# A change to a kernel

A Trainium2 kernel in Tile. Each change is traced through the code before it is run; then its result is given, and at the end why.

## The inputs

From the reference program:

~~~python
D_MODEL = 1024
BATCH = 1
SEQ = 1024
DEPTH = 1
D_MIX = D_MODEL
D_A = D_MIX // 2
D_B = D_MIX - D_A
N_HEADS_A = 4
HEAD_DIM_A = D_A // N_HEADS_A
CHUNK = 128
N_GROUPS_B = 4
GROUP_DIM_B = D_B // N_GROUPS_B
D_IN = 3 * D_A + 2 * D_B
EPS = 1e-6
kernel_name = "hybrid_gmlp_fnet_encoder_layer"
_first_inputs = setup_inputs
_narrow_inputs = setup_inputs
_drawn_inputs = setup_inputs
def setup_inputs(seed: int = 0) -> dict:
    key = jax.random.key(seed)
    ks = jax.random.split(key, 16)
    f32 = jnp.float32
    x = jax.random.normal(ks[0], (BATCH, SEQ, D_MODEL), f32)
    pre_g = 1.0 + 0.02 * jax.random.normal(ks[1], (DEPTH, D_MODEL), f32)
    post_g = 1.0 + 0.02 * jax.random.normal(ks[2], (DEPTH, D_MODEL), f32)
    w_in = jax.random.normal(ks[3], (DEPTH, D_MODEL, D_IN), f32) * D_MODEL ** -0.5
    ln_g = 1.0 + 0.02 * jax.random.normal(ks[4], (DEPTH, D_A), f32)
    ln_b = 0.02 * jax.random.normal(ks[5], (DEPTH, D_A), f32)
    w_s = jax.random.normal(ks[6], (DEPTH, N_HEADS_A, CHUNK, CHUNK), f32) * CHUNK ** -0.5
    b_s = 0.02 * jax.random.normal(ks[7], (DEPTH, N_HEADS_A, CHUNK), f32)
    w_f = jax.random.normal(ks[8], (DEPTH, N_GROUPS_B, GROUP_DIM_B, GROUP_DIM_B), f32) * GROUP_DIM_B ** -0.5
    b_f = 0.02 * jax.random.normal(ks[9], (DEPTH, N_GROUPS_B, GROUP_DIM_B), f32)
    w_out = jax.random.normal(ks[10], (DEPTH, D_MIX, D_MODEL), f32) * D_MIX ** -0.5
    return {"x": x, "pre_g": pre_g, "post_g": post_g, "w_in": w_in,
            "ln_g": ln_g, "ln_b": ln_b, "w_s": w_s, "b_s": b_s,
            "w_f": w_f, "b_f": b_f, "w_out": w_out}
def setup_inputs(seed=0):
    import zlib
    import numpy as np
    out = dict(_first_inputs(seed))
    spreads = {}
    factors = {}
    for name, (base, spread) in spreads.items():
        noise = np.random.default_rng([zlib.crc32(name.encode()), seed]).standard_normal(out[name].shape)
        drawn = base * np.exp(spread * noise) if base else spread * noise
        out[name] = __import__('jax').numpy.asarray(drawn.astype(out[name].dtype))
    for name, factor in factors.items():
        out[name] = (out[name] * factor).astype(out[name].dtype)
    return out
def setup_inputs(seed=0):
    out = dict(_narrow_inputs(seed))
    wider = {'post_g': 4.42, 'ln_g': 7.21, 'ln_b': 6.11, 'b_s': 6.78, 'b_f': 4.28}
    for name, times in wider.items():
        mean = out[name].mean()
        out[name] = (mean + times * (out[name] - mean)).astype(out[name].dtype)
    return out
def setup_inputs(seed=0):
    import zlib
    import numpy as np
    out = dict(_drawn_inputs(seed))
    spreads = {}
    factors = {}
    for name, (base, spread) in spreads.items():
        noise = np.random.default_rng([zlib.crc32(name.encode()), seed]).standard_normal(out[name].shape)
        drawn = base * np.exp(spread * noise) if base else spread * noise
        out[name] = __import__('jax').numpy.asarray(drawn.astype(out[name].dtype))
    for name, factor in factors.items():
        out[name] = (out[name] * factor).astype(out[name].dtype)
    return out
~~~

## The kernel

This version passes the check below.

~~~python
from contextlib import ExitStack
import concourse.bass as bass
import concourse.tile as tile
from concourse import mybir
from concourse.masks import make_identity
from concourse._compat import with_exitstack
F32 = mybir.dt.float32
F32R = mybir.dt.float32r
AF = mybir.ActivationFunctionType
ALU = mybir.AluOpType
PE = mybir.EngineType.PE
P = 128
S = 1024
D = 1024
KT = D // P
EPS = 1e-6
WARM = 9
RSQRT2 = 0.7071067811865476
@with_exitstack
def encoder_layer_kernel(
    ctx: ExitStack,
    tc: tile.TileContext,
    xT: bass.AP,
    x: bass.AP,
    w_nat: bass.AP,
    w_fea: bass.AP,
    w_out: bass.AP,
    w_sT: bass.AP,
    w_f: bass.AP,
    vec: bass.AP,
    b_s: bass.AP,
    post_g: bass.AP,
    dft: bass.AP,
    out: bass.AP,
):
    nc = tc.nc
    big = ctx.enter_context(tc.tile_pool(name="big", bufs=1))
    con = ctx.enter_context(tc.tile_pool(name="con", bufs=1))
    sm = ctx.enter_context(tc.tile_pool(name="sm", bufs=4))
    ps = ctx.enter_context(tc.tile_pool(name="ps", bufs=8, space=bass.MemoryType.PSUM))
    NS = 40
    def slot(name, shape=(P, 1024), dt=F32):
        return big.tile(list(shape), dt, tag="S", name=name, bufs=NS)
    def raw_slot(name):
        return big.tile([P, 1024], F32, tag="raw", name=name, bufs=4)
    def bank(name):
        return ps.tile([P, 512], F32, tag="ps", name=name)
    def split(src, hi, lo, hi_on_act=True):
        if hi_on_act:
            nc.scalar.copy(hi, src)
        else:
            nc.vector.tensor_copy(hi, src)
        nc.vector.tensor_tensor(lo, src, hi.bitcast(F32), op=ALU.subtract)
    def mm3(o, lh, ll, rh, rl, start, stop):
        nc.tensor.matmul(o, lh, rh, start=start, stop=False)
        nc.tensor.matmul(o, lh, rl, start=False, stop=False)
        nc.tensor.matmul(o, ll, rh, start=False, stop=stop)
    xr0 = raw_slot("xr0")
    wv0 = raw_slot("wv0")
    vec_sb = con.tile([P, 20], F32, name="vec_sb")
    nc.sync.dma_start(xr0[:, 0:512], xT[0, :, 0:512])
    nc.sync.dma_start(wv0[:, 0:512], w_nat[1, 0])
    nc.gpsimd.dma_start(vec_sb, vec)
    nc.sync.dma_start(xr0[:, 512:1024], xT[0, :, 512:1024])
    pre_g, ln_g, b_f, ln_b = (vec_sb[:, a:b] for a, b in ((0, 8), (8, 12), (12, 16), (16, 20)))
    ones = con.tile([P, P], F32, name="ones")
    nc.vector.memset(ones, 1.0)
    ones_r = con.tile([P, P], F32R, name="ones_r")
    nc.scalar.copy(ones_r, ones)
    expo = con.tile([P, 8], F32, name="expo")
    nc.gpsimd.memset(expo, -0.5)
    eps = con.tile([P, 1], F32, name="eps")
    nc.gpsimd.memset(eps, EPS)
    ident = con.tile([P, P], F32, name="ident")
    make_identity(nc, ident)
    def rsqrt(dst, src):
        nc.gpsimd.tensor_tensor(dst, src, expo[:, 0:src.shape[1]], op=ALU.pow)
    pe_order = tc.manual_schedule(engines={PE})
    ctx.enter_context(pe_order)
    warm = bank("warm")
    for i in range(WARM):
        nc.tensor.matmul(warm[:, 0:P], ones, ones, start=True, stop=True)
    halves = [slice(0, 512), slice(512, 1024)]
    hh, hl, wv = [], [], []
    sq = slot("sq")
    for kt in range(KT):
        if kt == 0:
            xr = xr0
        else:
            xr = raw_slot(f"xr{kt}")
            nc.sync.dma_start(xr, xT[kt])
        if kt % 2 == 0:
            wr = wv0 if kt == 0 else raw_slot(f"wv{kt}")
            wv.append((slot(f"wvh{kt}", (P, 2, 512), F32R), slot(f"wvl{kt}", (P, 2, 512), F32R)))
        wrv = wr.rearrange("p (k n) -> p k n", k=2)[:, kt % 2]
        wh, wl = (t[:, kt % 2] for t in wv[-1])
        if kt > 0:
            nc.sync.dma_start(wrv, w_nat[1, kt])
        h = slot(f"hh{kt}", dt=F32R)
        l = slot(f"hl{kt}", dt=F32R)
        hh.append(h)
        hl.append(l)
        if kt == 0:
            split(wrv, wh, wl, hi_on_act=False)
        for sl in (halves if kt == 0 else [slice(0, 1024)]):
            nc.scalar.activation(h[:, sl], xr[:, sl], AF.Copy, scale=pre_g[:, kt:kt + 1])
            nc.vector.scalar_tensor_tensor(l[:, sl], xr[:, sl], pre_g[:, kt:kt + 1], h[:, sl].bitcast(F32), op0=ALU.mult, op1=ALU.subtract)
        if kt > 0:
            split(wrv, wh, wl)
        if kt == 0:
            nc.scalar.activation(sq, xr, AF.Square)
        else:
            sq1 = slot(f"sq{kt}")
            nc.scalar.activation(sq1, xr, AF.Square)
            nc.vector.tensor_tensor(sq, sq, sq1, op=ALU.add)
    sqh = slot("sqh", dt=F32R)
    sql = slot("sql", dt=F32R)
    split(sq, sqh, sql)
    def tok(t, t1):
        return t[:, t1::8]
    def chunk(t, c):
        return t[:, c * P:(c + 1) * P]
    def row_sum(o, hi, lo, sl):
        nc.tensor.matmul(o, ones_r, hi[:, sl], start=True, stop=False)
        nc.tensor.matmul(o, ones_r, lo[:, sl], start=False, stop=True)
    rcol = con.tile([P, 16], F32, name="rcol")
    msq = con.tile([P, 8], F32, name="msq")
    R = con.tile([P, S], F32, name="R")
    Rq = slot("Rq")
    def stat_rows(i):
        prow = bank(f"prow{i}")
        row_sum(prow, sqh, sql, halves[i])
        nc.scalar.copy(Rq[:, halves[i]], prow)
    def diagonal(o, t, scale):
        nc.vector.scalar_tensor_tensor(sm.tile([P, P], F32, name="junk", bufs=2), t, scale, ident, op0=ALU.mult, op1=ALU.mult, accum_out=o)
    def stat_finish():
        for i in range(8):
            diagonal(msq[:, i:i + 1], chunk(Rq, i), 1.0 / D)
        nc.vector.tensor_scalar_add(msq, msq, EPS)
        rsqrt(rcol[:, 0:8], msq)
    def rstd_row():
        nc.scalar.activation(R, Rq, AF.Sqrt, bias=eps, scale=1.0 / D)
        nc.vector.reciprocal(R, R)
        t = slot("newton")
        nc.vector.tensor_tensor(t, R, R, op=ALU.mult)
        nc.vector.scalar_tensor_tensor(t, Rq, D * EPS, t, op0=ALU.add, op1=ALU.mult)
        nc.vector.tensor_scalar(t, t, -0.5 / D, 1.5, op0=ALU.mult, op1=ALU.add)
        nc.vector.tensor_tensor(R, R, t, op=ALU.mult)
        for i in range(8):
            diagonal(rcol[:, 8 + i:9 + i], tok(R, i), 1.0)
    v = []
    def v_finish(c, pv):
        if c % 2 == 0:
            v.append(slot(f"v{c}", (P, 2, 512)))
        vt = v[-1][:, c % 2]
        nc.scalar.activation(vt, pv, AF.Gelu, scale=rcol[:, c:c + 1])
        st = sm.tile([P, 6], F32, name="st")
        nc.vector.bn_stats(st, vt)
        mv = sm.tile([P, 2], F32, name="mv")
        nc.vector.bn_aggr(mv, st)
        ve = sm.tile([P, 1], F32, name="ve")
        nc.vector.tensor_scalar_add(ve, mv[:, 1:2], EPS)
        rs = sm.tile([P, 1], F32, name="rs")
        rsqrt(rs, ve)
        nc.vector.tensor_scalar(vt, vt, mv[:, 0:1], rs, op0=ALU.subtract, op1=ALU.mult)
    def v_step(pv, c, kt):
        wh, wl = (t[:, kt % 2] for t in wv[kt // 2])
        mm3(pv, chunk(hh[kt], c), chunk(hl[kt], c), wh, wl, kt == 0, kt == KT - 1)
    def load_pair(src, name):
        wr = raw_slot(f"{name}r")
        nc.sync.dma_start(wr.rearrange("p (k n) -> p k n", k=2), src.rearrange("k p n -> p k n"))
        wh = slot(f"{name}h", (P, 2, 512), F32R)
        wl = slot(f"{name}l", (P, 2, 512), F32R)
        split(wr.rearrange("p (k n) -> p k n", k=2), wh, wl)
        return wh, wl
    ws_sb = con.tile([P, 512], F32, name="ws_sb")
    Tb = con.tile([P, 512], F32, name="Tb")
    cs_sb = con.tile([P, 2, P], F32, name="cs_sb")
    wf_sb = con.tile([P, 512], F32, name="wf_sb")
    def const_load():
        nc.sync.dma_start(ws_sb, w_sT)
        nc.sync.dma_start(Tb, b_s.broadcast_to([P, 512]))
        nc.sync.dma_start(cs_sb, dft[:, 1040:1296].rearrange("p (a b) -> p a b", a=2))
        nc.sync.dma_start(wf_sb, w_f)
    pvs = [bank(f"pv{c}") for c in range(7)]
    for cs in (range(4), range(4, 7)):
        for term in range(3):
            for c in cs:
                nc.tensor.matmul(pvs[c], chunk((hl if term == 2 else hh)[0], c), wv[0][term == 1][:, 0], start=term == 0, stop=False)
    for kt in range(1, KT):
        for c in range(7):
            v_step(pvs[c], c, kt)
            if kt == KT - 1:
                v_finish(c, pvs[c])
            if kt == 5 and c in (3, 6):
                stat_rows(c // 6)
        if kt == 5:
            stat_finish()
            wz = [load_pair(w_nat[0, 2 * i:2 * i + 2], f"wz{i}") for i in range(4)]
            const_load()
            rstd_row()
    pv = bank("pv7")
    for kt in range(KT):
        v_step(pv, 7, kt)
    v_finish(7, pv)
    def feature_load(f):
        wr = raw_slot(f"wf{f}r")
        nc.sync.dma_start(wr, w_fea[f])
        wh = slot(f"wf{f}h", dt=F32R)
        wl = slot(f"wf{f}l", dt=F32R)
        split(wr, wh, wl)
        return wh, wl
    wq = [feature_load(f) for f in range(2)]
    dft_sb = slot("dft_sb", (P, 1040))
    nc.sync.dma_start(dft_sb, dft[:, 0:1040])
    z = []
    def z_block(t1):
        pz = bank(f"pz{t1}")
        for kt in range(KT):
            wh, wl = (t[:, kt % 2] for t in wz[kt // 2])
            mm3(pz, tok(hh[kt], t1), tok(hl[kt], t1), wh, wl, kt == 0, kt == KT - 1)
        if t1 % 2 == 0:
            z.append(slot(f"z{t1}", (P, 2, 512)))
        nc.scalar.activation(z[-1][:, t1 % 2], pz, AF.Copy, scale=rcol[:, 8 + t1:9 + t1])
    Z = []
    def dft_group(g):
        H = slot(f"H{g}", (P, 8, 130))
        for j in range(4):
            ph = bank(f"ph{g}{j}")
            for i, t1 in enumerate((j, j + 4)):
                nc.tensor.matmul(ph[:, i * 130:(i + 1) * 130], z[t1 // 2][:, t1 % 2, g * P:(g + 1) * P], dft_sb[:, t1 * 130:(t1 + 1) * 130], start=i == 0, stop=i == 1, skip_group_check=True)
            nc.scalar.copy(H[:, j::4, :], ph[:, 0:260].rearrange("p (i n) -> p i n", i=2))
        T = slot(f"T{g}", (P, 8, 130))
        nc.vector.tensor_tensor(T[:, 4:8], H[:, 0:4], H[:, 4:8], op=ALU.add)
        nc.vector.tensor_tensor(H[:, 4:8], H[:, 0:4], H[:, 4:8], op=ALU.subtract)
        nc.vector.tensor_tensor(T[:, 0:2], T[:, 4:6], T[:, 6:8], op=ALU.add)
        nc.vector.tensor_tensor(T[:, 2:4], T[:, 4:6], T[:, 6:8], op=ALU.subtract)
        Zg = slot(f"Z{g}", (P, 2, 8, 65))
        def ri(t):
            return t.rearrange("p (r k) -> p r k", r=2)
        def zz(a, b):
            if a <= b:
                flat = Zg.rearrange("p r k n -> p (r k) n")
                return flat[:, a:a + 8 + (b - a) + 1:8 + (b - a), :]
            flat = Zg.rearrange("p r k n -> p (r k) n")
            return flat[:, a:b + 8 + 1:8 + b - a, :]
        def tt(o, a, b, op):
            nc.vector.tensor_tensor(o, a, b, op=op)
        c0, d0, c1, d1 = (ri(T[:, i]) for i in range(4))
        b0, b1, b2, b3 = (ri(H[:, 4 + i]) for i in range(4))
        p_, m_, ep, em = (ri(T[:, 4 + i]) for i in range(4))
        tt(zz(0, 0), c0, d0, ALU.add)
        tt(zz(4, 4), c0, d0, ALU.subtract)
        tt(zz(2, 6), c1, d1[:, ::-1], ALU.add)
        tt(zz(6, 2), c1, d1[:, ::-1], ALU.subtract)
        tt(p_, b1, b3, ALU.add)
        tt(m_, b1, b3, ALU.subtract)
        tt(ep, b0, b2[:, ::-1], ALU.add)
        tt(em, b0, b2[:, ::-1], ALU.subtract)
        np_, nm = c0, c1
        tt(np_, m_, p_[:, ::-1], ALU.add)
        tt(nm, m_, p_[:, ::-1], ALU.subtract)
        def stt(o, n, c, e):
            nc.vector.scalar_tensor_tensor(o, n, c, e, op0=ALU.mult, op1=ALU.add)
        stt(zz(1, 7), np_, RSQRT2, ep)
        stt(zz(5, 3), np_, -RSQRT2, ep)
        stt(zz(7, 1), nm, RSQRT2, em)
        stt(zz(3, 5), nm, -RSQRT2, em)
        Z.append(Zg)
    cw = {}
    def channel_dft():
        cwh = slot("cwh", (P, 2, 512), F32R)
        cwl = slot("cwl", (P, 2, 512), F32R)
        for i in range(2):
            pc = bank(f"pc{i}")
            mm3(pc, csh[:, i], csl[:, i], wfh, wfl, True, True)
            split(pc, cwh[:, i], cwl[:, i])
            cw[i] = (cwh[:, i], cwl[:, i])
    def gate_bias():
        pt = bank("pt")
        row_sum(pt, wss[:, 0], wss[:, 1], slice(0, 512))
        for hd in range(4):
            sl = slice(hd * P, (hd + 1) * P)
            nc.vector.scalar_tensor_tensor(Tb[:, sl], pt[:, sl], ln_b[:, hd:hd + 1], Tb[:, sl], op0=ALU.mult, op1=ALU.add)
    wss = slot("wss", (P, 2, 512), F32R)
    split(ws_sb, wss[:, 0], wss[:, 1])
    for t1 in range(8):
        z_block(t1)
        if t1 == 4:
            gate_bias()
    def feature_tile(f, epilogue, between=None):
        wh, wl = wq[f]
        for half, sl in enumerate(halves):
            pf = bank(f"pf{f}{half}")
            for kt in range(KT):
                ks = slice(kt * P, (kt + 1) * P)
                mm3(pf, wh[:, ks], wl[:, ks], hh[kt][:, sl], hl[kt][:, sl], kt == 0, kt == KT - 1)
            if between and half == 0:
                between()
            epilogue(half, sl, pf)
        if f + 2 < 12:
            wq.append(feature_load(f + 2))
    Bf = []
    def fourier_group(g):
        Bg = slot(f"B{g}", (P, 8, P))
        Bf.append(Bg)
        gs = slice(g * P, (g + 1) * P)
        zs = Z[g]
        for half in range(2):
            pp = bank(f"pp{g}{half}")
            pq = bank(f"pq{g}{half}")
            for o, r in ((pp, 0), (pq, 1)):
                zh, zl = (t[:, r, half * 4:half * 4 + 4, :] for t in zs)
                mm3(o[:, 0:260], cw[r][0][:, gs], cw[r][1][:, gs], zh, zl, True, True)
            pb = sm.tile([P, 4, 65], F32, name="pb", bufs=2)
            nc.scalar.activation(pb.rearrange("p k n -> p (k n)"), pp[:, 0:260], AF.Identity, bias=b_f[:, g:g + 1])
            qv = pq[:, 0:260].rearrange("p (k n) -> p k n", k=4)
            nc.vector.tensor_tensor(Bg[:, half * 4:half * 4 + 4, 0:65], pb, qv, op=ALU.add)
            lo = 4 - half * 4
            rev = Bg[:, lo:lo + 4, 127:64:-1][:, ::-1, :]
            nc.vector.tensor_tensor(rev, pb[:, :, 1:64], qv[:, :, 1:64], op=ALU.subtract)
    A = {}
    def gate_head(hd):
        A[hd] = slot(f"A{hd}")
        hs = slice(hd * P, (hd + 1) * P)
        tb = Tb[:, hs].unsqueeze(1).broadcast_to([P, 4, P])
        for half, sl in enumerate(halves):
            pg = bank(f"pg{hd}{half}")
            for i in range(4):
                c = half * 4 + i
                nc.tensor.matmul(pg[:, i * P:(i + 1) * P], v[c // 2][:, c % 2, hs], ws_sb[:, hs], start=i == 0, stop=i == 3, skip_group_check=True)
            nc.vector.scalar_tensor_tensor(A[hd][:, sl].rearrange("p (c n) -> p c n", c=4), pg.rearrange("p (c n) -> p c n", c=4), ln_g[:, hd:hd + 1], tb, op0=ALU.mult, op1=ALU.add)
    mh, ml = [], []
    def scaled(pf, sl, func):
        t = sm.tile([P, 512], F32, name="t", bufs=4)
        nc.vector.tensor_tensor(t, pf, R[:, sl], op=ALU.mult)
        nc.scalar.activation(t, t, func)
        return t
    def u_epilogue(f):
        def run(half, sl, pf):
            t = scaled(pf, sl, AF.Gelu)
            nc.vector.tensor_tensor(A[f][:, sl], A[f][:, sl], t, op=ALU.mult)
        return run
    def g_epilogue(f, src):
        m0 = slot(f"mh{f}", dt=F32R)
        m1 = slot(f"ml{f}", dt=F32R)
        mh.append(m0)
        ml.append(m1)
        def run(half, sl, pf):
            t = scaled(pf, sl, AF.Silu)
            nc.vector.tensor_tensor(t, t, src[:, sl], op=ALU.mult)
            split(t, m0[:, sl], m1[:, sl])
        return run
    for f in range(4):
        feature_tile(f, u_epilogue(f), lambda: gate_head(f))
        dft_group(f)
        if f == 1:
            wfs = slot("wfs", (P, 2, 512), F32R)
            css = slot("css", (P, 2, 2, P), F32R)
            wfh, wfl, csh, csl = wfs[:, 0], wfs[:, 1], css[:, 0], css[:, 1]
            split(wf_sb, wfh, wfl)
            split(cs_sb, csh, csl)
    channel_dft()
    for f in range(4, 8):
        zs = slot(f"Zh{f - 4}", (P, 2, 8, 65), F32R), slot(f"Zl{f - 4}", (P, 2, 8, 65), F32R)
        split(Z[f - 4], *zs)
        Z[f - 4] = zs
        feature_tile(f, g_epilogue(f - 4, A[f - 4]))
        fourier_group(f - 4)
    woh, wol = [[], []], [[], []]
    def out_load(half, i):
        wr = raw_slot(f"wo{half}{i}")
        wrv = wr.rearrange("p (k n) -> p k n", k=2)
        nc.sync.dma_start(wrv, w_out[2 * i:2 * i + 2, :, half * 512:(half + 1) * 512].rearrange("k p n -> p k n"))
        wh = slot(f"wo{half}{i}h", (P, 2, 512), F32R)
        wl = slot(f"wo{half}{i}l", (P, 2, 512), F32R)
        split(wrv, wh, wl)
        woh[half].append(wh)
        wol[half].append(wl)
    for f in range(8, 12):
        feature_tile(f, g_epilogue(f - 4, Bf[f - 8].rearrange("p k n -> p (k n)")))
        out_load(0, f - 8)
    for i in range(4):
        out_load(1, i)
    pg_sb = slot("pg_sb")
    nc.sync.dma_start(pg_sb, post_g.broadcast_to([P, D]))
    nc.vector.tensor_scalar_mul(pg_sb, pg_sb, float(D) ** 0.5)
    x_t = x.rearrange("(c p) d -> c p d", c=8)
    out_t = out.rearrange("(c p) d -> c p d", c=8)
    xin, yt, ssq = {}, {}, {}
    def x_load(i):
        xin[i] = raw_slot(f"x{i}")
        nc.sync.dma_start(xin[i], x_t[i])
    def y_part(i, j, lo, hi):
        w = hi - lo
        half, a = lo // 512, lo % 512
        py = bank(f"py{i}{j}")[:, 0:w]
        ss = slice(i * P, (i + 1) * P)
        for e in range(8):
            mm3(py, mh[e][:, ss], ml[e][:, ss], woh[half][e // 2][:, e % 2, a:a + w], wol[half][e // 2][:, e % 2, a:a + w], e == 0, e == 7)
        if j == 0:
            ssq[i] = sm.tile([P, 4], F32, name="ssq")
            yt[i] = slot(f"y{i}")
        jk = sm.tile([P, 512], F32, name="jk", bufs=2)
        nc.scalar.activation(jk[:, 0:w], py, AF.Square, accum_out=ssq[i][:, j:j + 1])
        return py
    def y_scale(i, py, lo, hi):
        nc.vector.tensor_tensor(yt[i][:, lo:hi], py, pg_sb[:, lo:hi], op=ALU.mult)
    def y_tile(i, parts, outs):
        n = len(parts)
        part = sm.tile([P, 1], F32, name="part")
        rs = sm.tile([P, 1], F32, name="rsy")
        for j, (lo, hi) in enumerate(parts):
            py = y_part(i, j, lo, hi)
            if j < n - 1:
                y_scale(i, py, lo, hi)
                prev = D * EPS if j == 0 else part
                nc.vector.tensor_scalar_add(part, ssq[i][:, j:j + 1], prev)
            yield
        nc.vector.tensor_tensor(part, ssq[i][:, n - 1:n], part, op=ALU.add)
        rsqrt(rs, part)
        y_scale(i, py, lo, hi)
        for lo, hi in outs:
            nc.vector.scalar_tensor_tensor(yt[i][:, lo:hi], yt[i][:, lo:hi], rs, xin[i][:, lo:hi], op0=ALU.mult, op1=ALU.add)
            nc.sync.dma_start(out_t[i][:, lo:hi], yt[i][:, lo:hi])
        yield
    parts = [(0, 512), (512, 1024)]
    for i in range(3):
        x_load(i)
    first = [y_tile(i, parts, [(0, D)]) for i in range(2)]
    for _ in range(3):
        for g in first:
            next(g)
    for i in range(2, 8):
        if i > 2:
            x_load(i)
        last = i == 7
        for _ in y_tile(i, [(0, 512), (512, 768), (768, 1024)] if last else parts, [(0, 384), (384, 768), (768, 1024)] if last else [(0, D)]):
            pass
def _dft_consts():
    import numpy as np
    t2, t1, k2 = np.arange(128)[:, None, None], np.arange(8)[None, :, None], np.arange(65)[None, None, :]
    a = 2 * np.pi * ((k2 * (8 * t2 + t1)) % 1024) / 1024
    m = np.stack([np.cos(a), -np.sin(a)], axis=2).reshape(128, 1040)
    c = np.arange(128)
    b = 2 * np.pi * ((c[:, None] * c[None, :]) % 128) / 128
    n = 1.0 / np.sqrt(1024.0 * 128.0)
    return np.concatenate([m, n * np.cos(b), n * np.sin(b)], axis=1).astype(np.float32)
def kernel(**inputs):
    import numpy as np
    import concourse.bacc as _bacc
    from concourse.bass_utils import run_bass_kernel_spmd as _run
    a = {k: np.asarray(v) for k, v in inputs.items()}
    x = a["x"][0]
    w = a["w_in"][0]
    u, v, ga, z, gb = (w[:, i * 512:(i + 1) * 512] for i in range(5))
    fea = np.concatenate([u, ga, gb], axis=1).reshape(8, 128, 12, 128).transpose(2, 1, 0, 3).reshape(12, 128, 1024)
    arrays = {
        "xT": x.T.reshape(8, 128, 1024),
        "x": x,
        "w_nat": np.stack([z.reshape(8, 128, 512), v.reshape(8, 128, 512)]),
        "w_fea": fea,
        "w_out": a["w_out"][0].reshape(8, 128, 1024),
        "w_sT": a["w_s"][0].transpose(2, 0, 1).reshape(128, 512),
        "w_f": a["w_f"][0].transpose(1, 0, 2).reshape(128, 512),
        "vec": np.concatenate([a["pre_g"].reshape(8, 128).T, a["ln_g"].reshape(4, 128).T, a["b_f"].reshape(4, 128).T, a["ln_b"].reshape(4, 128).T], axis=1),
        "b_s": a["b_s"].reshape(1, 512),
        "post_g": a["post_g"].reshape(1, 1024),
        "dft": _dft_consts(),
    }
    arrays = {f"in_{k}": np.ascontiguousarray(v) for k, v in arrays.items()}
    nc = _bacc.Bacc("TRN2", target_bir_lowering=False, num_devices=1)
    args = {k[3:]: nc.dram_tensor(k, v.shape, mybir.dt.from_np(v.dtype), kind="ExternalInput").ap() for k, v in arrays.items()}
    args["out"] = nc.dram_tensor("out_0", (S, D), F32, kind="ExternalOutput").ap()
    with tile.TileContext(nc) as tc:
        encoder_layer_kernel(tc, **args)
    r = _run(nc, [arrays], core_ids=[0])
    return r.results[0]["out_0"].reshape(1, S, D)
~~~

## The check

Each version is built for the chip and then run in the instruction-level simulator with its race detector on. The run must end, and the outputs must be finite and agree with the reference within bounds. A version can fail by a data race, a semaphore race, a deadlock, NaN or inf, wrong values, a read of memory that it has not written, or a refusal by the build. The simulator fills memory that was never written with NaN and refuses most reads of bytes that still belong to an earlier tile. Tile gives a tile its slot at its first write; tiles of one tag take their slots in the order in which the code first writes them, while other ready work may be reordered; a deadlock over slots is found when the kernel is built.

## Change 1, to the kernel above

~~~diff
--- before.py
+++ after.py
@@ -38,7 +38,7 @@
     con = ctx.enter_context(tc.tile_pool(name="con", bufs=1))
     sm = ctx.enter_context(tc.tile_pool(name="sm", bufs=4))
     ps = ctx.enter_context(tc.tile_pool(name="ps", bufs=8, space=bass.MemoryType.PSUM))
-    NS = 40
+    NS = 24
     def slot(name, shape=(P, 1024), dt=F32):
         return big.tile(list(shape), dt, tag="S", name=name, bufs=NS)
     def raw_slot(name):
@@ -81,7 +81,8 @@
     for i in range(WARM):
         nc.tensor.matmul(warm[:, 0:P], ones, ones, start=True, stop=True)
     halves = [slice(0, 512), slice(512, 1024)]
-    hh, hl, wv = [], [], []
+    hh, hl = (big.tile([P, KT, S], F32R, name=n) for n in ("hh", "hl"))
+    wv = []
     sq = slot("sq")
     for kt in range(KT):
         if kt == 0:
@@ -96,10 +97,7 @@
         wh, wl = (t[:, kt % 2] for t in wv[-1])
         if kt > 0:
             nc.sync.dma_start(wrv, w_nat[1, kt])
-        h = slot(f"hh{kt}", dt=F32R)
-        l = slot(f"hl{kt}", dt=F32R)
-        hh.append(h)
-        hl.append(l)
+        h, l = hh[:, kt], hl[:, kt]
         if kt == 0:
             split(wrv, wh, wl, hi_on_act=False)
         for sl in (halves if kt == 0 else [slice(0, 1024)]):
@@ -165,7 +163,7 @@
         nc.vector.tensor_scalar(vt, vt, mv[:, 0:1], rs, op0=ALU.subtract, op1=ALU.mult)
     def v_step(pv, c, kt):
         wh, wl = (t[:, kt % 2] for t in wv[kt // 2])
-        mm3(pv, chunk(hh[kt], c), chunk(hl[kt], c), wh, wl, kt == 0, kt == KT - 1)
+        mm3(pv, chunk(hh[:, kt], c), chunk(hl[:, kt], c), wh, wl, kt == 0, kt == KT - 1)
     def load_pair(src, name):
         wr = raw_slot(f"{name}r")
         nc.sync.dma_start(wr.rearrange("p (k n) -> p k n", k=2), src.rearrange("k p n -> p k n"))
@@ -186,7 +184,7 @@
     for cs in (range(4), range(4, 7)):
         for term in range(3):
             for c in cs:
-                nc.tensor.matmul(pvs[c], chunk((hl if term == 2 else hh)[0], c), wv[0][term == 1][:, 0], start=term == 0, stop=False)
+                nc.tensor.matmul(pvs[c], chunk((hl if term == 2 else hh)[:, 0], c), wv[0][term == 1][:, 0], start=term == 0, stop=False)
     for kt in range(1, KT):
         for c in range(7):
             v_step(pvs[c], c, kt)
@@ -210,15 +208,21 @@
         wl = slot(f"wf{f}l", dt=F32R)
         split(wr, wh, wl)
         return wh, wl
-    wq = [feature_load(f) for f in range(2)]
-    dft_sb = slot("dft_sb", (P, 1040))
-    nc.sync.dma_start(dft_sb, dft[:, 0:1040])
     z = []
+    def z_gather(t1):
+        g = slot(f"zgh{t1}", (P, KT, P), F32R), slot(f"zgl{t1}", (P, KT, P), F32R)
+        for o, h in zip(g, (hh, hl)):
+            nc.vector.tensor_copy(o, h.bitcast(F32)[:, :, t1::8])
+        return g
+    zg = {0: z_gather(0)}
     def z_block(t1):
+        if t1 < 7:
+            zg[t1 + 1] = z_gather(t1 + 1)
+        gh, gl = zg[t1]
         pz = bank(f"pz{t1}")
         for kt in range(KT):
             wh, wl = (t[:, kt % 2] for t in wz[kt // 2])
-            mm3(pz, tok(hh[kt], t1), tok(hl[kt], t1), wh, wl, kt == 0, kt == KT - 1)
+            mm3(pz, gh[:, kt], gl[:, kt], wh, wl, kt == 0, kt == KT - 1)
         if t1 % 2 == 0:
             z.append(slot(f"z{t1}", (P, 2, 512)))
         nc.scalar.activation(z[-1][:, t1 % 2], pz, AF.Copy, scale=rcol[:, 8 + t1:9 + t1])
@@ -286,15 +290,21 @@
     split(ws_sb, wss[:, 0], wss[:, 1])
     for t1 in range(8):
         z_block(t1)
-        if t1 == 4:
+        if t1 == 1:
             gate_bias()
+            wq = [feature_load(0)]
+        elif t1 == 5:
+            dft_sb = slot("dft_sb", (P, 1040))
+            nc.sync.dma_start(dft_sb, dft[:, 0:1040])
+        elif t1 == 6:
+            wq.append(feature_load(1))
     def feature_tile(f, epilogue, between=None):
         wh, wl = wq[f]
         for half, sl in enumerate(halves):
             pf = bank(f"pf{f}{half}")
             for kt in range(KT):
                 ks = slice(kt * P, (kt + 1) * P)
-                mm3(pf, wh[:, ks], wl[:, ks], hh[kt][:, sl], hl[kt][:, sl], kt == 0, kt == KT - 1)
+                mm3(pf, wh[:, ks], wl[:, ks], hh[:, kt, sl], hl[:, kt, sl], kt == 0, kt == KT - 1)
             if between and half == 0:
                 between()
             epilogue(half, sl, pf)
~~~

### Trace

1. The hunks, in order.
- `NS = 40` becomes `NS = 24`: tag "S" of pool `big`.
- `hh`, `hl` become two tiles `[P, KT, S]` F32R in `big` (bufs=1), outside tag "S".
- `h, l = hh[:, kt], hl[:, kt]` replaces sixteen slot tiles.
- `v_step` and the kt=0 matmuls index `hh[:, kt]` and `[:, 0]`.
- New `z_gather` takes two "S" tiles per t1 and copies strided columns on VectorE; `z_block` reads them.
- `feature_load(0)`, `dft_sb` and `feature_load(1)` move into the z loop; `gate_bias` moves from t1=4 to t1=1.
- `feature_tile` indexes `hh[:, kt, sl]`.

2. Space. The largest "S" tile is 1040 fp32, or 4160 bytes per partition. Before: 40 × 4160 = 166400. After: 24 × 4160 = 99840, plus 2 × 8 × 1024 × 4 = 65536, which gives 165376. The total falls by 1024 bytes, so room is not the issue.

3. Do the two new tiles share one slot? They are named `hh` and `hl`. Existing inline tiles such as `name="junk"` carry only a name and no variable, so the name can serve as the tag. Two names give two tags with one buffer each, and each tile is created once.

4. Operands of the gather. `nc.vector.tensor_copy(o, h.bitcast(F32)[:, :, t1::8])` reads [128, 8, 128], and `o` is `(P, KT, P)`, so the shapes agree. Both sides are in SBUF on VectorE. Column j of `gh[:, kt]` is hh[kt] at 8j + t1, which is what `tok(hh[kt], t1)` read. For t1=0 the columns are 0, 8, …, 1016; for t1=4 they are 4, …, 1020; for t1=7 they are 7, …, 1023. The values are already rounded F32R bits, and the output is F32R. Every kt block was written by the input loop before the gather is coded, and Tile tracks that dependency.

5. Names moved later. `wq[0]` is created after z_block(1) and `wq[1]` after z_block(6); both are first read in `feature_tile`, after the z loop. `dft_sb` is filled at t1=5 and read in `dft_group`. `gate_bias` at t1=1 reads `wss`, written by `split(ws_sb, wss[:, 0], wss[:, 1])` before the loop, and `Tb`, loaded by `const_load`. The `Tb` that `gate_bias` writes is needed first in `gate_head`. All are written in time.

6. "S" slots through the v phase, counted as tiles already written whose last reader is later in the code. Input: `sq` 1, `wv` 8, one `sq1`: 10. At kt=5: `wv` 8, `Rq` 1, `wz` 8, `newton` 1: 18. At kt=7: `wv` 8, `wz` 8, `v` 4: 20. After pv7 the `wv` tiles go: 12 remain.

7. The z loop. Before it: 12 + `zg[0]` 2 + `wss` 1 = 15. Trip 0: `zg[1]` makes 17 and `z0` 18, then `zg[0]` goes: 16. Trip 1: `zg[2]` 18, then `zg[1]` goes, `wss` goes after `gate_bias`, `feature_load(0)` brings 17. Trip 4: `zg[5]` and `z4` peak at 21. Trip 6: live are `wz` 8, `v` 4, z 4, `zg[6]` 2, `zg[7]` 2, `wq` 2, `dft_sb` 1 = 23. After `zg[6]` goes and `feature_load(1)` comes, 23 again. After trip 7: `v` 4, z 4, `wq` 4, `dft_sb` 1 = 13. It fits.

8. Features 0 to 3. At f=2: 13 + A 3 + Z 2 + `wfs`, `css` 2 = 20, then H, T, Z make 23. At f=3: `A3` makes 22 and then `v` goes. At the end: A 4, Z 4, `wq` 4, `wfs`, `css` = 14. It fits.

9. Features 4 to 7 climb to about 20, with `cwh`, `cwl` and the Zh/Zl pair. They end with m 8, B 4, `wq` 4 = 16 once `cw` is dead.

10. Features 8 to 11. At f=10, when `ml6` is first written: m 14, B 2, `wq` 4, `wo` 4 = 24, exactly the limit. At f=11, `ml7` would be tile 25: m 16, B 1, `wq` 2, `wo` 6. Is that a deadlock? The second half's matmuls on TensorE read `wf11` and write their own bank `pf111`; they do not depend on `ml7`. They can finish, and `wf11h`, `wf11l` are released, so `ml7` gets a slot. The old count of 41 against 40 closes the same way, by this independent release.

11. The output weights. After f=11: m 16 (`mh`, `ml`) and `wo0` i=0..2, 6, then `out_load(0, 3)` adds 2: 24. `Bf` and `wq` are dead. All 24 slots are held. Next in the code is `for i in range(4): out_load(1, i)`, whose first write is `wo10h`. Which of the 24 can be released?

12. `mh[e]`, `ml[e]` are read by `y_part` with `ss = slice(i * P, (i + 1) * P)` for every i from 0 to 7; their last reader is tile 7. `woh[0]`, `wol[0]` are read with half=0 in every tile, last in tile 7 by the part (0, 512). So all 24 are held until i=7.

13. Can the matmuls of tile 7 run before `wo10h` exists? The part (512, 1024) of tile 0 reads `woh[1][e // 2]`, and TensorE follows the code under `tc.manual_schedule(engines={PE})`. For `first`, TensorE meets tile 0 half 0, tile 1 half 0, then tile 0 half 1. That third part needs `wo10h`. `wo10h` needs a slot from m or `wo0`, whose releases need tile 7, later on TensorE. The cycle is closed. Moreover `yt[i]`, also tag "S", must follow `wo13l` and `pg_sb` in first-write order.

14. Why the old count escaped: with 40 slots, `hh` and `hl` released 16 after f=11. The need is m 16 + `wo` 16 + `pg_sb` 1 = 33 plus the `y` tiles, below 40. Now `hh` and `hl` sit in their own 65536 bytes, unreachable for tag "S", and 33 exceeds 24.

15. Weighing: indices, operands, values and space hold. The slot shortage at `out_load(1, 0)` does not depend on the schedule, since no legal order releases a slot. The build should find that cycle before any simulation. Forecast: deadlock.

Verdict before the run: it deadlocks (chance of passing: 3 in 100).

### Result

The version deadlocked.

~~~text
DeadlockException: Deadlock detected!
Tile wo10h_1997 (needed by I-1999, InstTensorCopy from kernel.py::50) is waiting for a slot of tag 'S' of pool 'big' (bufs=24); all of that tag's slots are held by mh0_1311, mh1_1410, mh2_1509, mh3_1608, mh4_1703, mh5_1779, mh6_1855, mh7_1925, ml0_1312, ml1_1411, ml2_1510, ml3_1609, ml4_1704, ml5_1780, ml6_1856, ml7_1926, wo00h_1775, wo00l_1776, wo01h_1851, wo01l_1852, wo02h_1921, wo02l_1922, wo03h_1991, wo03l_1992.
Tile x0_2022 (needed by I-2023, InstDMACopy from kernel.py::403) is waiting for a slot of tag 'raw' of pool 'big' (bufs=4); all of that tag's slots are held by wo10_1995, wo11_2001, wo12_2007, wo13_2013.
If the tiles on a line above must be live at the same time, raise bufs= for their tag or give some of them another tag.
  line 485, in kernel: with tile.TileContext(nc) as tc:
~~~

## Trying a fix

Steps 11 to 14 found this fault: `wo10h_1997` needs one of 24 'S' slots, held by the sixteen `mh`, `ml` and eight `wo0` tiles until output tile 7. The 'raw' line, `x0_2022` behind `wo10` to `wo13`, follows. The repair reuses the dead bytes of `hh` and `hl`.

~~~diff
--- before.py
+++ after.py
@@ -82,5 +82,5 @@
         nc.tensor.matmul(warm[:, 0:P], ones, ones, start=True, stop=True)
     halves = [slice(0, 512), slice(512, 1024)]
-    hh, hl = (big.tile([P, KT, S], F32R, name=n) for n in ("hh", "hl"))
+    hh, hl = (big.tile([P, KT, S], F32R, tag=n, name=n, bufs=1) for n in ("hh", "hl"))
     wv = []
     sq = slot("sq")
@@ -383,6 +383,9 @@
         wrv = wr.rearrange("p (k n) -> p k n", k=2)
         nc.sync.dma_start(wrv, w_out[2 * i:2 * i + 2, :, half * 512:(half + 1) * 512].rearrange("k p n -> p k n"))
-        wh = slot(f"wo{half}{i}h", (P, 2, 512), F32R)
-        wl = slot(f"wo{half}{i}l", (P, 2, 512), F32R)
+        if half == 0:
+            wh = slot(f"wo{half}{i}h", (P, 2, 512), F32R)
+            wl = slot(f"wo{half}{i}l", (P, 2, 512), F32R)
+        else:
+            wh, wl = wo1[:, i], wo1[:, 4 + i]
         split(wrv, wh, wl)
         woh[half].append(wh)
@@ -391,7 +394,9 @@
         feature_tile(f, g_epilogue(f - 4, Bf[f - 8].rearrange("p k n -> p (k n)")))
         out_load(0, f - 8)
+    wo1 = big.tile([P, 8, 2, 512], F32R, tag="hh", name="wo1", bufs=1)
     for i in range(4):
         out_load(1, i)
-    pg_sb = slot("pg_sb")
+    ys = big.tile([P, 8, D], F32, tag="hl", name="ys", bufs=1)
+    pg_sb = ys[:, 7]
     nc.sync.dma_start(pg_sb, post_g.broadcast_to([P, D]))
     nc.vector.tensor_scalar_mul(pg_sb, pg_sb, float(D) ** 0.5)
@@ -411,5 +416,5 @@
         if j == 0:
             ssq[i] = sm.tile([P, 4], F32, name="ssq")
-            yt[i] = slot(f"y{i}")
+            yt[i] = ys[:, i % 7]
         jk = sm.tile([P, 512], F32, name="jk", bufs=2)
         nc.scalar.activation(jk[:, 0:w], py, AF.Square, accum_out=ssq[i][:, j:j + 1])
~~~

`hh` and `hl` are last read by feature 11, which needs nothing from `wo1` or `ys`, so both waits end. Tag 'S' stops at 24, a count the message shows was reached. Each successor takes 32768 bytes, the size of its predecessor, so space is unchanged. The risks are the two explicit tags and `y7` reusing the bytes of `y0`, whose output DMA must finish first; Tile tracks that within `ys`. A pass is likely. Chance of passing: 88 in 100.

The patched version passed the check.

The patched version passed, so both waits are gone under the check; it was not run on a chip. The patch cures the fault: `wo1` and `ys` take over bytes whose last readers in feature 11 need neither, and the change stays whole. It gives up some freedom: every split into `wo1` waits for the whole of `hh`, and `pg_sb` for the whole of `hl`. The explicit tags were not tested alone.

## Why change 1 failed

The rule that decides the case comes from the code and the message: tiles needed at once may not exceed the slots of their tag. The output phase needs 16 + 16 = 32 for `mh`, `ml` and the output weights alone, before `pg_sb` and the `y` tiles. Before the change the same lines were protected because `hh` and `hl` were sixteen tiles of tag "S", whose slots came back after f=11.

On a chip. The build stops while the instructions are being ordered, so no program exists and nothing reaches a chip.

The trace in hindsight. Steps 11 to 13 hold and decided it. Step 10's argument that `ml7`, the 25th tile, gets a slot is borne out, since the message names `ml7` among the holders. Step 3 rested on a guess that the names give `hh` and `hl` two tags; a deadlock first met at `wo10h` supports it, because a shared single slot would have stopped the build at `hl`. The patched version writes the two tags out. Step 11 did not foresee the second wait, `x0` on tag "raw", which follows from the first and went with it. No second fault showed.

To carry over. When a change lowers the `bufs` of a shared tag, even if it also takes tiles out of that tag, recount the tag in every later phase. The build deadlocks where all its slots are held by tiles whose last reader cannot run before the next first write; a holder whose last reader comes later in the code but does not depend on that write, such as `wf11h` for `ml7`, still gives its slot back.
